# A change to a kernel

A Trainium2 kernel in Tile. Each change is traced through the code before it is run; then its result is given, and at the end why.

## The inputs

From the reference program:

~~~python
D_MODEL = 1024
BATCH = 1
SEQ = 512
DEPTH = 2
D_MIX = D_MODEL
HG_HEADS = 4
HG_DK = 128
HG_DV = 128
HG_W = HG_HEADS * HG_DV
HG_CHUNK = 64
NSA_HEADS = 8
NSA_KV_HEADS = 2
NSA_DH = 64
NSA_G = NSA_HEADS // NSA_KV_HEADS
NSA_W = NSA_HEADS * NSA_DH
KV_W = NSA_KV_HEADS * NSA_DH
CMP_BLOCK = 32
CMP_STRIDE = 16
CMP_HIDDEN = 128
SLC_BLOCK = 64
SLC_TOPK = 16
SLC_Q_BLOCK = 64
WINDOW = 512
Q_BLOCK = 128
FORCE_SCORE = 1e4
ROPE_THETA = 500000.0
ROPE_DIM = NSA_DH // 4
PLE_DIM = 256
RMS_EPS = 1e-6
IN_SPLITS = (HG_W,) * 5 + (NSA_W,) + (KV_W,) * 6 + (3 * NSA_HEADS, NSA_W)
IN_COLS = 5 * HG_W + NSA_W + 6 * KV_W + 3 * NSA_HEADS + NSA_W
MEM_LEN = 256
CONV_WIDTH = 256
CONV_K = 3
RET_HEADS = 4
RET_QK_DIM = 64
RET_V_DIM = 128
RET_CHUNK = 128
RET_QK = RET_HEADS * RET_QK_DIM
RET_V = RET_HEADS * RET_V_DIM
ROPE_BASE = 10000.0
SG_GROUPS = 4
SG_GROUP_DIM = 64
SG_WIDTH = SG_GROUPS * SG_GROUP_DIM
SG_CHUNK = 128
N_BRANCH = 3
XA_HEADS = 4
XA_HEAD_DIM = D_MODEL // XA_HEADS
def setup_inputs(seed=0):
    out = dict(first_inputs(seed))
    for name, value in second_inputs(seed + 1).items():
        if name != "x":
            out[name + "_2"] = value
    return out
def setup_inputs(seed=0):
    import zlib
    import numpy as np
    out = dict(_drawn_inputs(seed))
    spreads = {}
    factors = {'hgrn_onorm_g': 3.812,
     'nsa_qnorm_g': 8.0,
     'nsa_knorm_g': 8.0,
     'cmp_pe': 4.693,
     'ple_norm_g': 4.327,
     'ret_gn_2': 7.25,
     'sg_ln_2': 8.0,
     'norm_xa_2': 8.0,
     'norm_mem_2': 8.0,
     'norm_ffn_2': 2.951,
     'final_norm_2': 2.854}
    for name, (base, spread) in spreads.items():
        noise = np.random.default_rng([zlib.crc32(name.encode()), seed]).standard_normal(out[name].shape)
        drawn = base * np.exp(spread * noise) if base else spread * noise
        out[name] = __import__('jax').numpy.asarray(drawn.astype(out[name].dtype))
    for name, factor in factors.items():
        out[name] = (out[name] * factor).astype(out[name].dtype)
    return out
~~~

## The kernel

This version passes the check below. Parts that the changes do not touch are left out, as marked.

~~~python
import numpy as np
from contextlib import ExitStack
import concourse.bass as bass
import concourse.tile as tile
from concourse import mybir
from concourse._compat import with_exitstack
FT = mybir.dt.float32
FR = mybir.dt.float32r
BF = mybir.dt.bfloat16
U8 = mybir.dt.uint8
AF = mybir.ActivationFunctionType
OP = mybir.AluOpType
AX = mybir.AxisListType.X
# ... lines 14 to 17 left out
TT = 4
# ... lines 19 to 42 left out
        for nm in ("nz", "hgo", "hz"):
# ... lines 44 to 50 left out
        for nm in ("rq", "rk"):
# ... lines 52 to 79 left out
        for nm, c in (("hf", HF), ("hi", HI)):
            for i in range(4):
                out[nm, l, i] = fm(cols(l, c, 512)[i * 256:(i + 1) * 256])
        for nm, c in (("hq", HQ), ("hgo", HGO), ("hz", HZ)):
            for i in range(4):
                out[nm, l, i] = fm(cols(l, c + i * 128))
        for nm, c in (("nq", NQ), ("nz", NZ)):
# ... lines 87 to 89 left out
        for nm, c in (("ksl", KSL), ("kwn", KWN), ("kcm", KCM), ("vcm", VCM)):
# ... lines 91 to 107 left out
        def c2(nm, n, perm=None):
# ... lines 109 to 142 left out
def consts():
# ... lines 144 to 152 left out
    for l, h in enumerate(LEVELS):
        second = (i % (2 * h)) >= h
# ... lines 155 to 215 left out
    for nm, _ in PORDER:
# ... lines 217 to 236 left out
    return np.ascontiguousarray(np.concatenate(out, axis=1))
# ... lines 238 to 285 left out
class Kern:
    def __init__(self, ctx, tc, w, x, p, mem, prm, cst, sgw, rows, out):
# ... lines 288 to 293 left out
        self.sp = pool("small", bufs=1)
# ... lines 295 to 302 left out
    def slot(self, name="a", dt=FT):
        return self.ap.tile([128, 512], dt, name=name, tag="a", bufs=self.NSLOT)
    def yslot(self, name="y", dt=FR):
        return self.ap.tile([128, 512], dt, name=name, tag="a", bufs=self.NSLOT)
    def small(self, shape, name="sm", dt=FT, bufs=8):
# ... lines 308 to 337 left out
    def ahead(self):
        with self.tc.high_priority(offset=None if self.wi else 0):
            self._ahead()
    def _ahead(self):
        self.load_to(self.wi + self.RAW + 1)
        while self.split_i < min(self.dma_i, self.wi + self.HLB):
# ... lines 344 to 346 left out
            if key[0] == "cw1":
                continue
# ... lines 349 to 352 left out
            for o in range(0, n, m):
                c = slice(o, o + m)
                self.nc.scalar.activation(h[:, c], t[:, c], AF.Copy)
# ... lines 356 to 378 left out
    def acc_fm(self, ps, wh, wl, xs, n=T, first=True, last=True):
        mm = self.nc.tensor.matmul
        for k, (xh, xl) in enumerate(xs):
# ... lines 382 to 402 left out
    def lin_tm(self, keys, ncol, xs, ntt=TT):
        mm = self.nc.tensor.matmul
# ... lines 405 to 408 left out
        for key in keys:
            wh, wl = self.chunk(key, ncol)
            for kk in range(wh.shape[1]):
                xh, xl = xs[k]
                for t in range(ntt):
                    s = slice(t * 128, (t + 1) * 128)
# ... lines 415 to 420 left out
    def split(self, src, name="y", scale=None):
        h, lo = self.yslot(name + "h"), self.yslot(name + "l")
        self.nc.scalar.activation(h, src, AF.Copy)
        self.nc.vector.tensor_tensor(lo, src, h.bitcast(FT), op=OP.subtract)
        return h, lo
    def stacked(self, src, name):
        xs = [self.yslot(name) for _ in range(2)]
        for x, (a, b) in zip(xs, (HALVES, HALVES[::-1])):
            self.nc.scalar.activation(x[a], src[a], AF.Copy)
# ... lines 430 to 438 left out
    def warm(self, after):
        self.nc.scalar.activation(self.small([128, 1], "warm", bufs=2), after[:, :1], AF.Sqrt, scale=0.0, bias=self.eps)
    def norm_tile(self, k, m=512):
# ... lines 442 to 445 left out
        for o in range(0, 512, m):
            c = slice(o, o + m)
            nc.scalar.activation(xh[:, c], h[:, c], AF.Copy, scale=g)
            nc.vector.scalar_tensor_tensor(xl[:, c], h[:, c], g, xh[:, c].bitcast(FT), op0=OP.mult, op1=OP.subtract)
        self.xs.append((xh, xl))
    def norm_full(self, k, N):
# ... lines 452 to 455 left out
        self.nc.scalar.activation(xh, t, AF.Copy)
        self.nc.vector.tensor_tensor(xl, t, xh.bitcast(FT), op=OP.subtract)
        return xh, xl
    def sumsq(self, h, first, n, late=False):
# ... lines 460 to 464 left out
        else:
            acc = self.slot("nacc")
            eng = nc.vector if late else nc.gpsimd
            eng.tensor_tensor(acc[:, :n], self.nacc[:, :n], sq[:, :n], op=OP.add)
            self.nacc = acc
    def rsqrt(self, out, ps, scale):
        nc = self.nc
        nc.scalar.activation(out, ps, AF.Sqrt, scale=scale, bias=self.eps[:out.shape[0]])
        nc.vector.reciprocal(out, out)
    def norm_cols(self, acc, n):
# ... lines 475 to 479 left out
        rc = self.small([128, 4, 2], "rc", bufs=3)
# ... lines 481 to 488 left out
    def total(self, ps, sq, ones=None):
        for i, x in enumerate(sq):
            self.nc.tensor.matmul(ps, lhsT=ones or self.ones_r, rhs=x, start=i == 0, stop=i == 1)
    def norm_rows(self, rc, n):
        ps = self.spread([rc[:, t, 0:1] for t in range(n // 128)])
        rs = self.ap.tile([128, 512], FT, name="rs", tag="rs", bufs=2)
        self.nc.scalar.activation(rs[:, :n], ps[:, :n], AF.Copy)
# ... lines 496 to 500 left out
    def start(self):
# ... lines 502 to 504 left out
        nc.scalar.activation(self.small([128, 1], "warm", bufs=2), self.ones[:, :1], AF.Square)
# ... lines 506 to 533 left out
        def load(nm, dt=FT, eng=None):
# ... lines 535 to 553 left out
        nc.vector.tensor_scalar(self.qg, self.P("qg"), 0.125, None, op0=OP.mult)
        self.og = self.cp.tile([128, L], FT, name="og4")
        nc.vector.tensor_scalar(self.og, self.P("onorm"), 0.25, None, op0=OP.mult)
        self.rg = self.cp.tile([128, L * 4], FT, name="rg2")
        nc.vector.tensor_scalar(self.rg, self.P("rgn"), 0.5, None, op0=OP.mult)
    def P(self, nm, l=None):
# ... lines 560 to 565 left out
        for nm, dt in (("lm", FR), ("lt", FR), ("lmask", U8), ("causal", BF), ("cmask", BF)):
            self.load(nm, dt)
        for nm in ("blk2", "ncos", "nsin"):
# ... lines 569 to 571 left out
        for nm in ("rcos", "rsin", "decay", "zeta", "xi", "cd", "tril"):
            self.load(nm)
    def first(self, l):
# ... lines 575 to 596 left out
        self.norm_begin(self.P("ple", l))
        for m in range(8):
# ... lines 599 to 603 left out
            nc.vector.tensor_tensor(self.h[m], ps, self.h[m], op=OP.add)
# ... lines 605 to 608 left out
        self.norm_begin(self.P("norm_g", 1) if l == 0 else self.P("nmix", 0), None)
        def pg(m, ps):
            z = self.evac(ps, N.rs, "pg")
            nc.scalar.activation(z, z, AF.Tanh, scale=0.5)
            if m == 7:
                self.warm(z)
            nc.vector.scalar_tensor_tensor(z, z, 1.0, pp[m], op0=OP.add, op1=OP.mult)
            nc.vector.tensor_tensor(self.h[m], self.h[m], z, op=OP.add)
# ... lines 617 to 622 left out
    def first_fill(self, l, xs, gate):
# ... lines 624 to 626 left out
        st = self.small([128, 6, 4, 2], "qkst", bufs=1)
        self.rq = st
# ... lines 629 to 636 left out
        def norm_out(i):
            e = self.slot("half")
            nc.vector.tensor_copy(e.rearrange("p (t h d) -> p t h d", h=2, d=64),
                                  st[:, 4 + i, :, :, None].to_broadcast([128, 4, 2, 64]))
            ps = self.spread([e[:, t * 128:(t + 1) * 128] for t in range(TT)])
            k = ks[i]
            nc.vector.tensor_tensor(k, k, ps, op=OP.mult)
            nc.scalar.activation(self.kh[:, i], k, AF.Copy)
            nc.vector.tensor_tensor(self.kl[:, i], k, self.kh[:, i].bitcast(FT), op=OP.subtract)
        def gate_in(nm, i):
            ps = yield from lin((nm, l, i), xs)
            t = self.slot("th")
            nc.scalar.activation(t, ps, AF.Tanh, scale=0.5)
            if nm == "hgo":
                nc.gpsimd.tensor_scalar(t, t, 1.0, None, op0=OP.add)
                es.append(t)
                return
            nc.vector.scalar_tensor_tensor(t, t, 1.0, ps, op0=OP.add, op1=OP.mult)
# ... lines 655 to 658 left out
            for c in range(4):
                s = slice(c * 128, (c + 1) * 128)
# ... lines 661 to 670 left out
                self.q1.append(self.split(rs[i], "q1"))
            else:
                ks.append(rs[i])
        for i in range(6):
            ps = yield from lin(("nq", l, i) if i < 4 else (("ksl", "kwn")[i - 4], l), xs)
            sq = self.slot("qsq")
            nc.scalar.activation(sq, ps, AF.Square)
            sqs.append(sq)
            q = self.slot("q")
            g = self.qg[:, l:l + 1] if i < 4 else self.P("kg", l)[:, i - 3:i - 2]
            nc.scalar.activation(q, ps, AF.Copy, scale=g)
            rs.append(self.rope(q))
            if i < 4:
                self.q0.append(q)
            if i:
                norm_in(i - 1)
                rotated(i - 1)
            yield
        small = [lambda: (norm_in(5), rotated(5)), norm_all]
        small += [lambda i=i: norm_out(i) for i in range(2)]
# ... lines 691 to 699 stand in the diff
        big = [(nm, i) for nm in ("nz", "hgo", "hz") for i in range(4)]
        for nm, i in big:
            if (nm, i) == ("hz", 0):
                for k in range(2):
                    s = self.slot("pin")
                    nc.gpsimd.dma_start(s, self.p[l, :, k, :])
                    pin.append(s)
            for _ in gate_in(nm, i):
                if small:
                    small.pop(0)()
                yield
            if small:
                small.pop(0)()
            yield
        for m in self.ple(l, px, 0):
            yield
        self.px = px
    def ple(self, l, px, i):
        wh, wl = self.chunk(("wpp", l, i), 128)
        for m in range(4):
# ... lines 720 to 722 left out
            self.nc.scalar.activation(t, ps, AF.Copy, scale=0.5)
# ... lines 724 to 726 left out
    def hgrn_in(self, l, xs, N):
# ... lines 728 to 732 left out
        for t in range(TT):
            fl = self.slot("fl")
            nc.scalar.activation(fl, pf[t], AF.Copy, scale=N.rc[:, t:t + 1])
# ... lines 736 to 743 left out
        for t in range(TT):
            v = self.slot("V")
            nc.scalar.activation(v, pv[t], AF.Copy, scale=N.rc[:, t:t + 1])
            self.V.append(v)
        pv = self.lin_tm([("vtm", l, i) for i in range(3)], 280, xs)
        self.gth = self.small([128, 4, 24], "gth", bufs=1)
        self.vt = []
        for t in range(TT):
# ... lines 752 to 755 left out
            nc.scalar.activation(self.gth[:, t, :], pv[t][:, 256:280], AF.Tanh, scale=0.5)
# ... lines 757 to 759 left out
        for h, todo in enumerate(((0,), (0, 1), (0, 1), ())):
            ps = self.lin_fm(("hq", l, h), xs)
            self.hq.append(self.slot("hq"))
            with self.tc.high_priority(offset=300):
# ... lines 764 to 766 left out
    def forget(self, l):
# ... lines 768 to 771 left out
        for t in range(TT):
            e = self.slot("ee")
            nc.vector.scalar_tensor_tensor(e, fls[t], -1.0, fls[t], op0=OP.mult, op1=OP.min)
            last = nc.scalar.activation(e, e, AF.Exp)
            ln1.append(e)
        with self.tc.issue_after(last.ins):
            for t in range(TT):
                last = nc.scalar.activation(ln1[t], ln1[t], AF.Ln, bias=1.0)
        self.lf = []
        for t in range(TT):
# ... lines 782 to 784 left out
            with self.tc.issue_after(last.ins):
                e = nc.scalar.activation(fl, fl, AF.Exp)
                if l:
                    e = nc.scalar.activation(lsig, lsig, AF.Exp)
            if l:
                nc.vector.tensor_tensor(fl, fl, omlb, op=OP.mult)
                nc.vector.tensor_tensor(lsig, lsig, omlb, op=OP.mult)
                nc.vector.scalar_tensor_tensor(lsig, lsig, 1e-18, lb, op0=OP.max, op1=OP.add)
            self.lf.append(lsig)
        if l:
            with self.tc.issue_after(e.ins):
                for t in range(TT):
                    nc.scalar.activation(self.lf[t], self.lf[t], AF.Ln)
    def lower_bound(self):
# ... lines 799 to 806 left out
        nc.scalar.activation(e0, e0, AF.Exp)
        nc.scalar.activation(e1, e1, AF.Exp)
        nc.vector.tensor_tensor(mx, e0, e1, op=OP.add)
        nc.vector.reciprocal(mx, mx)
# ... lines 811 to 813 left out
    def hgrn_mix(self, l):
        nc = self.nc
        mm = nc.tensor.matmul
# ... lines 817 to 820 left out
        self.ost = self.small([128, 16], "ost", bufs=1)
# ... lines 822 to 825 left out
        def chunk_in(c):
# ... lines 827 to 830 left out
            for h in range(4):
                s = slice(h * 128, (h + 1) * 128)
# ... lines 833 to 835 left out
            nc.scalar.activation(kq[:, :, :256], pk.rearrange("p (h t) -> p h t", h=2), AF.Copy)
            kd = None
            if c < 3:
# ... lines 839 to 842 left out
                nc.scalar.activation(kd, pw, AF.Exp)
                nc.gpsimd.tensor_tensor(kd, kd, kt, op=OP.mult)
            cs[c] = (lf, kq, kd, self.small([128, 4], "ebl", bufs=2), self.slot("A"), self.slot("qb"))
        def levels(c, p):
            lf, kq, kd, ebl, A, qb = cs[c]
            Es = [self.slot("E").rearrange("p (l h t) -> p l h t", l=2, h=2) for _ in range(4)]
            for half in range(2):
                for h in range(2):
                    s = slice((2 * p + h) * 128, (2 * p + h) * 128 + 128)
# ... lines 852 to 858 left out
                    for k in range(2):
                        nc.scalar.activation(Es[half * 2 + k][:, :, h], pn[:, k * 256:k * 256 + 256].rearrange("p (l t) -> p l t", l=2),
                                             AF.Exp)
                for i, hs in list(enumerate(LEVELS[:-1]))[half * 4:half * 4 + 4]:
                    z = Es[i // 2][:, i % 2].rearrange("p h (b u i) -> p (h b) u i", u=2, i=hs)
                    b0 = kq[:, p, :]
                    src = bass.AP(tensor=b0.tensor, offset=b0.offset,
                                  ap=[list(b0.ap[0]), [2 * hs, 128 // hs], [Q0 + hs, 2], [1, hs]])
                    nc.vector.tensor_tensor(z, z, src, op=OP.mult)
            cum, odd = Es[3][:, 0], Es[3][:, 1]
            q = kq[:, p, Q0:Q0 + 256]
            nc.gpsimd.tensor_copy(ebl[:, 2 * p:2 * p + 2], cum[:, :, 127])
            nc.gpsimd.tensor_tensor(qb[:, p * 256:p * 256 + 256], cum.rearrange("p h t -> p (h t)"), q, op=OP.mult)
            b0 = kq[:, p, 256:]
            dst = bass.AP(tensor=b0.tensor, offset=b0.offset, ap=[list(b0.ap[0]), [320, 2], [32, 2], [1, 32]])
            nc.vector.tensor_tensor(dst, odd.rearrange("p h (g i) -> p h g i", g=2)[:, :, :, :32],
                                    q.rearrange("p (h g i u) -> p h g i u", h=2, g=2, u=2)[:, :, :, :, 1], op=OP.mult)
            return Es
        def scores(c, p, Es):
            lf, kq, kd, ebl, A, qb = cs[c]
            second = lambda a, hs: a.rearrange("p (b u i) -> p b u i", u=2, i=hs)[:, :, 1, :]
            pa, pb, pc = self.xbank("pa"), self.xbank("pb"), self.xbank("pg")
            at = lambda i: (pc, i * 128) if i < 2 else (pa, (i - 2) * 128)
            for h in range(2):
# ... lines 883 to 889 stand in the diff
            a3 = a.rearrange("p (h t) -> p h t", h=2)
            nc.vector.tensor_tensor(a3, pb[:, 64:320].rearrange("p (h t) -> p h t", h=2),
                                    self.ident[:, None, :].to_broadcast([128, 2, 128]), op=OP.mult)
            for i, hs in enumerate(LEVELS[:2]):
                for r in range(0, 128, 2 * hs):
                    src = pc[r:r + hs, i * 128:i * 128 + 128].rearrange("p (h t) -> p h t", h=2)
                    nc.scalar.activation(a3[r:r + hs, :, r + hs:r + 2 * hs], src[:, :, r // 2:r // 2 + hs], AF.Copy)
            f = lambda x, hs: x.rearrange("p (b i) -> p b i", i=hs)
            for i, hs in list(enumerate(LEVELS))[2:-1]:
                nc.vector.copy_predicated(second(a, hs), f(lmask[:, i], hs), f(pa[:, (i - 2) * 128:(i - 1) * 128], hs))
            b0 = pb[:, :]
            src = bass.AP(tensor=b0.tensor, offset=b0.offset, ap=[list(b0.ap[0]), [320, 2], [1, 64]])
            nc.vector.copy_predicated(a.rearrange("p (h b u) -> p h b u", h=2, u=2)[:, :, :, 1],
                                      lmask[:, 6].rearrange("p (h t) -> p h t", h=2), src)
        def chunk_out(c, S):
            lf, kq, kd, ebl, A, qb = cs.pop(c)
            V = self.V[c]
            po = self.xbank("po")
            for h in range(4):
                s = slice(h * 128, (h + 1) * 128)
# ... lines 910 to 916 left out
            for h in range(4):
                s = slice(h * 128, (h + 1) * 128)
# ... lines 919 to 922 left out
            else:
                for h in range(4):
                    s = slice(h * 128, (h + 1) * 128)
                    nc.vector.scalar_tensor_tensor(Sn[:, s], S[:, s], ebl[:, h:h + 1], pd[:, s], op0=OP.mult, op1=OP.add)
# ... lines 927 to 930 left out
        E = {0: levels(0, 0)}
        S = None
        for i, (c, p) in enumerate(units):
# ... lines 934 to 937 left out
            if i < 7:
                E[i + 1] = levels(*units[i + 1])
            self.pump(self.HPUMP[2 * i])
            if p == 0 and c:
                S = chunk_out(c - 1, S)
            scores(c, p, E.pop(i))
# ... lines 944 to 949 left out
    def stat_cols(self, ps, sq, o, rhs):
        n = rhs.shape[1]
        for t in range(TT):
            self.nc.tensor.matmul(ps[:, (o + t) * n:(o + t + 1) * n], lhsT=sq[:, t * 128:(t + 1) * 128], rhs=rhs,
                                  start=True, stop=True)
    def squares(self, ps, st, name):
        o, sq = self.slot(name), self.slot("sq")
        self.nc.scalar.activation(o, ps, AF.Copy)
        for i in range(4):
            s = slice(i * 128, (i + 1) * 128)
            self.nc.scalar.activation(sq[:, s], o[:, s], AF.Square, accum_out=st[:, i:i + 1])
        return o
    def scaled(self, o, r, eng):
        o3 = o.rearrange("p (i e) -> p i e", i=4)
        eng.tensor_tensor(o3, o3, r[:, :, None].to_broadcast([128, 4, 128]), op=OP.mult)
        return o
    def turned(self, o):
        ps = self.xbank("spr")
        for i in range(4):
            s = slice(i * 128, (i + 1) * 128)
            self.nc.tensor.transpose(ps[:, s], o[:, s], self.ident)
        return ps
    def stat_inv(self, ps, n, scale, name):
        r = self.small([128, 16], name, bufs=2)
        self.rsqrt(r[:, :n], ps[:, :n], scale)
        return r
    def spread(self, cols):
        ps = self.xbank("spr")
        for t, c in enumerate(cols):
            c = c if c.shape[1] == 128 else c.to_broadcast([128, 128])
            self.nc.tensor.transpose(ps[:, t * 128:(t + 1) * 128], c, self.ident)
        return ps
    def hgrn_out(self, l, c):
# ... lines 983 to 988 left out
        self.nc.scalar.activation(self.O[c], ps, AF.Copy, scale=self.og[:, l:l + 1])
    ROT = [(i + 8) % 16 if i < 16 else i for i in range(32)]
    ROT2 = [(i + 16) % 32 for i in range(32)]
    def rope(self, q, tab="n", rot=None):
# ... lines 993 to 998 left out
        nc.gpsimd.tensor_tensor(o, o, sh, op=OP.add)
        return o
    def compress(self, l, s, cm):
        nc = self.nc
        mm = nc.tensor.matmul
        pe = self.P("pe", l)[:, s * 32:(s + 1) * 32]
        kk = []
        for x in range(2):
# ... lines 1007 to 1010 left out
            for kv in range(2):
                src = cm[kv * 64:kv * 64 + 64].rearrange("p (b i u) -> p b i u", i=8, u=2)
                for par in range(2):
                    pr = slice(par * 64, par * 64 + 64)
                    b = pe[kv * 64:kv * 64 + 64, x * 16:x * 16 + 16].rearrange("p (i u) -> p i u", u=2)[:, None, :, par]
                    nc.vector.tensor_tensor(t3[pr, kv, :32 - x], src[:, x:, :, par], b.to_broadcast([64, 32 - x, 8]), op=OP.add)
# ... lines 1017 to 1024 left out
        hT, th = self.small([128, 2, 64], "hid", bufs=2), self.small([128, 64], "hth", bufs=2)
        with self.tc.high_priority(offset=300):
            nc.scalar.activation(th, ps[:, :64], AF.Tanh, scale=0.5)
            nc.vector.scalar_tensor_tensor(hT[:, 0], th, 1.0, ps[:, :64], op0=OP.add, op1=OP.mult)
# ... lines 1029 to 1031 left out
        mm(p2[:, :64], lhsT=hT.rearrange("p a c -> p (a c)"), rhs=self.P("cw2", l)[:, s * 64:(s + 1) * 64], start=True, stop=True)
        if s:
            vc = self.small([128, 128], "vc", bufs=1)
            self.vc = [self.small([128, 128], "vc" + x, dt=FR, bufs=1) for x in "hab"]
# ... lines 1036 to 1038 left out
            for i in range(4):
                r = slice(i * 32, i * 32 + 32)
                nc.scalar.activation(vc[r, (i % 2) * 64:(i % 2) * 64 + 64], p2[r, :64], AF.Copy, scale=0.5)
# ... lines 1042 to 1045 left out
        kc = self.small([64, 2, 64], "kc", bufs=1)
        sq = self.small([64, 64], "kcsq", bufs=1)
        r = self.small([64, 2], "kcr", bufs=1)
        with self.tc.high_priority(offset=300):
            nc.scalar.activation(kc[:, 0], p2[:64, :64], AF.Copy, scale=0.5)
            nc.scalar.activation(sq, kc[:, 0], AF.Square, accum_out=r[:, 0:1])
            nc.scalar.activation(r[:, 1:2], r[:, 0:1], AF.Sqrt, scale=1.0 / 64, bias=self.eps[:64])
            nc.vector.reciprocal(r[:, 1:2], r[:, 1:2])
# ... lines 1054 to 1058 left out
        self.kc = self.small([128, 64], "kcT", bufs=2)
        nc.gpsimd.memset(self.kc, 0.0)
        for kv in range(2):
            r, c = slice(kv * 64, kv * 64 + 64), slice(kv * 32, kv * 32 + 32)
            nc.vector.tensor_scalar(self.kc[r, c], p3[r, c], self.P("kg", l)[r, 0:1], None, op0=OP.mult)
    def nsa_cmp(self, t, step):
        nc = self.nc
        mm = nc.tensor.matmul
        ts = slice(t * 128, (t + 1) * 128)
        if step:
            P = self.Pc.pop(0)
            pt = self.xbank("ptc")
            for jj in range(2):
                nc.tensor.transpose(pt[:, jj * 128:jj * 128 + 128], P[:, jj * 128:jj * 128 + 128], self.ident)
            for jj in range(2):
                nc.vector.tensor_copy(self.pc[jj][:, ts], pt[:, jj * 128:jj * 128 + 128])
            return
        if t == 0:
            self.pc = [self.slot("pcT") for _ in range(2)]
            self.Pc = []
        S = self.xbank("Sc")
        mm(S[:, :256].rearrange("p (j c) -> p j c", j=4), lhsT=self.identb,
           rhs=self.c["cmask"][:, None, t * 64:t * 64 + 64].to_broadcast([128, 4, 64]), start=True, stop=False)
        for j in range(4):
            mm(S[:, j * 64:j * 64 + 64], lhsT=self.q0[j][:, ts], rhs=self.kc, start=False, stop=j == 3)
        nm, sm = self.small([128, 8], "cnm", bufs=2), self.small([128, 8], "csm", bufs=2)
        P = self.slot("Pc")
        self.Pc.append(P)
        P3 = P[:, :256].rearrange("p (h c) -> p h c", c=32)
        f = lambda t: t[:, :256].rearrange("p (j h c) -> p j h c", h=2, c=32)
        nc.vector.tensor_tensor(f(P), f(S), self.rq[:, :4, t, :, None].to_broadcast([128, 4, 2, 32]), op=OP.mult)
        nc.vector.tensor_reduce(nm, P3, axis=AX, op=OP.max)
        nc.vector.tensor_scalar(nm, nm, -1e20, None, op0=OP.max)
        nc.vector.tensor_tensor(P3, P3, nm[:, :, None].to_broadcast([128, 8, 32]), op=OP.subtract)
        nc.scalar.activation(P[:, :256], P[:, :256], AF.Exp)
        nc.vector.tensor_reduce(sm, P3, axis=AX, op=OP.add)
        nc.vector.tensor_scalar(sm, sm, 1e-30, 4.0, op0=OP.max, op1=OP.mult)
        nc.vector.reciprocal(sm, sm)
        g = self.gth[:, t, :].rearrange("p (j b h) -> p j b h", b=3, h=2)[:, :, 0, :]
        s3 = sm.rearrange("p (j h) -> p j h", h=2)
        nc.vector.scalar_tensor_tensor(s3, g, 1.0, s3, op0=OP.add, op1=OP.mult)
        nc.vector.tensor_tensor(P3, P3, sm[:, :, None].to_broadcast([128, 8, 32]), op=OP.mult)
    def cmp_split(self):
        nc = self.nc
        pcs, self.pc = self.pc, [self.yslot("pcs") for _ in range(4)]
        for j, x in enumerate(self.pc):
            a, b = HALVES[::1 - j % 2 * 2]
            nc.gpsimd.tensor_copy(x[a], pcs[j // 2][a])
            nc.gpsimd.tensor_tensor(x[b], pcs[j // 2][a], x[a].bitcast(FT), op=OP.subtract)
    def nsa_pairs(self, l, begin):
        nc = self.nc
        mm = nc.tensor.matmul
        po = [None]
        def probs(j, t, bs):
            ts = slice(t * 128, (t + 1) * 128)
            n = 128 * (t + 1)
            nb = len(bs)
            nm, sm = self.small([128, 2, 2], "nm", bufs=4), self.small([128, 2, 2], "sm", bufs=4)
            Ss = [self.xbank("S") for _ in range(2)]
            bb = slice(bs[0], bs[-1] + 1)
            os = [S[:, :nb * n].rearrange("p (b s) -> p b s", b=nb) for S in Ss]
            qh, ql = self.q1[j]
            for i, (x, k) in enumerate(((qh, self.kh), (ql, self.kh), (qh, self.kl))):
                for o, hs in zip(os, HALVES):
                    mm(o, lhsT=x[hs, ts], rhs=k[hs, bb, :n], start=i == 0, stop=False)
            for o in os:
                mm(o[:, :, n - 128:], lhsT=self.identb, rhs=self.c["causal"][:, None, :].to_broadcast([128, nb, 128]),
# ... lines 1126 to 1151 stand in the diff
            PTs = []
            for hd in range(2):
                pt = self.xbank("pt")
                for k, b in enumerate(bs):
                    for i in range(t + 1):
                        s = slice(i * 128, (i + 1) * 128)
# ... lines 1158 to 1164 stand in the diff
                        nc.vector.tensor_copy(PT[:, :m], pt[:, :m])
                PTs.append(PT)
            return PTs
        def values(j, t, bs, PTs):
            ts = slice(t * 128, (t + 1) * 128)
            n = 128 * (t + 1)
            if t == TT - 1 and bs[0] == 0:
                po[0] = self.xbank("no")
            for k, b in enumerate(bs):
                for i in range(t + 1):
                    for hd in range(2):
                        v = self.vt[i][:, b * 128 + hd * 64:b * 128 + hd * 64 + 64]
                        mm(po[0][hd * 64:hd * 64 + 64, ts], lhsT=v, rhs=PTs[hd][:, k * n + i * 128:k * n + (i + 1) * 128],
                           start=t == TT - 1 and b == 0 and i == 0, stop=False)
            if t == 0:
                mm(po[0], lhsT=self.vc[0], rhs=self.pc[j], start=False, stop=False)
                mm(po[0], lhsT=self.vc[1 + j % 2], rhs=self.pc[j], start=False, stop=True)
                O = self.slot("on")
                nc.vector.tensor_tensor(O, po[0], self.nzg[j], op=OP.mult)
                self.yn.append(self.split(O, "y"))
        branches = [((0, 1),), ((0, 1),), ((0,), (1,)), ((0,), (1,))]
        units = [(j, t, bs) for j in range(4) for t in reversed(range(TT)) for bs in branches[t]]
        n = len(units)
        Ps = {}
        with self.tc.manual_schedule(engines={mybir.EngineType.PE}):
            PTs = {}
            for i in range(n + 3):
                if i < n:
                    Ps[i] = probs(*units[i])
                if 0 <= i - 2 < n:
                    PTs[i - 2] = turn(*units[i - 2][1:], Ps.pop(i - 2))
# ... lines 1196 to 1202 left out
    def second(self, l):
# ... lines 1204 to 1208 left out
        for t in range(TT):
            v = self.slot("rv")
            nc.scalar.activation(v, pv[t], AF.Copy, scale=N.rc[:, t:t + 1])
            mu = self.small([128, 4], "rmu", bufs=2)
            v4 = v.rearrange("p (h e) -> p h e", h=4)
            nc.vector.tensor_reduce(mu, v4, axis=AX, op=OP.add)
            nc.vector.scalar_tensor_tensor(v4, mu[:, :, None].to_broadcast([128, 4, 128]), -1.0 / 128, v4,
                                           op0=OP.mult, op1=OP.add)
# ... lines 1217 to 1219 left out
        for t in range(TT):
# ... lines 1221 to 1223 left out
            nc.scalar.activation(v, pv[t][:, :256], AF.Gelu_apprx_tanh, scale=N.rc[:, t:t + 1])
            sv.append(v)
        self.sg_norm(l, sv)
        q = [self.rope(self.evac(self.lin_fm(("rq", l, i), xs), N.rs, "rq"), "r", self.ROT2) for i in range(2)]
# ... lines 1228 to 1234 left out
        def gin(i):
            g = self.evac(self.lin_fm(("g", l, i), xs), N.rs, "g")
            th = self.slot("thg")
            nc.scalar.activation(th, g, AF.Tanh, scale=0.5)
            nc.vector.scalar_tensor_tensor(g, th, 1.0, g, op0=OP.add, op1=OP.mult)
# ... lines 1240 to 1253 left out
        for m in range(8):
# ... lines 1255 to 1257 left out
            for nm in ("ga", "gb", "gc"):
                g = self.evac(self.lin_fm((nm, l, m), xs), N.rs, nm)
                nc.scalar.activation(g, g, AF.Tanh, scale=0.5)
# ... lines 1261 to 1263 left out
            for i, y in enumerate((ya, yb, yc)):
# ... lines 1265 to 1267 left out
                nc.vector.scalar_tensor_tensor(gs[i], gs[i], 1.0, ps, op0=OP.add, op1=OP.mult)
            nc.gpsimd.tensor_tensor(gs[0], gs[0], gs[1], op=OP.add)
            nc.gpsimd.tensor_tensor(gs[0], gs[0], gs[2], op=OP.add)
            ms.append(self.split(gs[0], "mg"))
        xk = self.mem_keys(l, *mem)
        self.norm_begin(self.P("nxa", l))
        for m in range(8):
            ps = self.lin_fm(("wo", l, m), ms)
            nc.vector.scalar_tensor_tensor(self.h[m], ps, 0.5, self.h[m], op0=OP.mult, op1=OP.add)
# ... lines 1277 to 1287 left out
        self.norm_begin(self.P("nffn", l))
        for m in range(8):
# ... lines 1290 to 1294 left out
            nc.vector.tensor_tensor(self.h[m], ps, self.h[m], op=OP.add)
# ... lines 1296 to 1299 left out
        for gi, nf in enumerate(FGROUPS):
# ... lines 1301 to 1309 left out
            if last:
                self.norm_begin(self.P("nmix", 1) if l == 0 else self.prm[:, POFF["final"][0]:POFF["final"][0] + 8])
# ... lines 1312 to 1314 left out
            for m in range(8):
                ps = self.lin_fm(("w2", l, gi, m), ys)
                nc.vector.tensor_tensor(self.h[m], ps, self.h[m], op=OP.add)
# ... lines 1318 to 1320 left out
    def conv(self, l, i, cv):
        nc = self.nc
        cw = self.P("conv", l)
# ... lines 1324 to 1326 left out
        nc.vector.scalar_tensor_tensor(y[:, 1:], z[:, :511], cw[:, 2 + i:3 + i], y[:, 1:], op0=OP.mult, op1=OP.add)
        nc.vector.scalar_tensor_tensor(y[:, 2:], z[:, :510], cw[:, i:1 + i], y[:, 2:], op0=OP.mult, op1=OP.add)
        nc.gpsimd.tensor_tensor(y, y, ab, op=OP.mult)
        return self.split(y, "ya")
    def sg_norm(self, l, sv):
# ... lines 1332 to 1337 left out
        nc.gpsimd.tensor_tensor(self.sgw, self.sgw, self.c["tril"][:, None, :].to_broadcast([128, 4, 128]), op=OP.mult)
        for t in range(TT):
            st = self.small([128, 6], "bns", bufs=2)
            mv = self.small([128, 2], "bnm", bufs=2)
            r = self.small([128, 1], "bnr", bufs=2)
            nc.vector.bn_stats(st, sv[t][:, :256])
            nc.vector.bn_aggr(mv, st)
            nc.scalar.activation(r, mv[:, 1:2], AF.Sqrt, bias=self.eps)
            nc.vector.reciprocal(r, r)
            nc.vector.tensor_scalar(sv[t][:, :256], sv[t][:, :256], mv[:, 0:1], r, op0=OP.subtract, op1=OP.mult)
            nc.gpsimd.tensor_tensor(sv[t][:, :256], sv[t][:, :256], self.sgr[:, 256:], op=OP.mult)
    def sgate(self, l, j, xs, N, sv):
# ... lines 1350 to 1360 left out
        nc.vector.tensor_tensor(t.rearrange("p (n c) -> p n c", n=4), ps.rearrange("p (n c) -> p n c", n=4),
                                b[:, None, :].to_broadcast([128, 4, 128]), op=OP.add)
        nc.gpsimd.tensor_tensor(t, t, u, op=OP.mult)
        return self.split(t, "yc")
    def retention(self, l, q, k, v):
        nc = self.nc
        mm = nc.tensor.matmul
        rd = []
        st = self.small([128, 16], "rst", bufs=1)
        Rs, qxs = [], []
        for j in range(2):
            qx = self.slot("qx")
            xi = self.c["xi"][:, j * 128:(j + 1) * 128]
            nc.gpsimd.tensor_tensor(qx.rearrange("p (n c) -> p n c", n=4), q[j].rearrange("p (n c) -> p n c", n=4),
                                    xi[:, None, :].to_broadcast([128, 4, 128]), op=OP.mult)
            qxs.append(qx)
        def state(j):
            pk = self.xbank("rkt")
            for n in range(3):
                s = slice(n * 128, (n + 1) * 128)
                nc.tensor.transpose(pk[:, s], k[j][:, s], self.ident)
            kt = self.slot("rkT")
            z = self.c["zeta"][:, None, 2 * j:2 * j + 2, None].to_broadcast([128, 3, 2, 64])
# ... lines 1384 to 1393 left out
            for n in range(1, 3):
                a, b = slice((n - 1) * 128, n * 128), slice(n * 128, (n + 1) * 128)
                nc.vector.scalar_tensor_tensor(R[:, b], R[:, a], self.c["cd"][:, j:j + 1], pr[:, b], op0=OP.mult, op1=OP.add)
            Rs.append(R)
        def scores(h):
            j, g = divmod(h, 2)
            gs = slice(g * 64, g * 64 + 64)
            psc = self.xbank("rsc")
            for n in range(4):
                s = slice(n * 128, (n + 1) * 128)
# ... lines 1404 to 1406 left out
            nc.vector.tensor_tensor(sc.rearrange("p (n c) -> p n c", n=4), psc.rearrange("p (n c) -> p n c", n=4),
                                    dec[:, None, :].to_broadcast([128, 4, 128]), op=OP.mult)
            return sc
        def values(h, sc):
            j, g = divmod(h, 2)
            gs = slice(g * 64, g * 64 + 64)
            po = self.xbank("ro")
            for n in range(1, 4):
                s = slice(n * 128, (n + 1) * 128)
                mm(po[:, s], lhsT=qxs[j][gs, s], rhs=Rs[j][gs, (n - 1) * 128:n * 128], start=n == 1, stop=False)
            for n in range(4):
                s = slice(n * 128, (n + 1) * 128)
# ... lines 1419 to 1432 left out
    def mem_prep(self, l):
        nc = self.nc
        g = self.P("nmem", l)
# ... lines 1436 to 1443 left out
        for k in range(4):
# ... lines 1445 to 1448 left out
            for i in range(2):
                s = slice(i * 256, i * 256 + 256)
                gg = g[:, 2 * k + i:2 * k + i + 1]
                nc.scalar.activation(h[:, s], t[:, s], AF.Copy, scale=gg)
# ... lines 1453 to 1458 left out
            else:
                nc.gpsimd.tensor_tensor(acc, acc, sq, op=OP.add)
            if k < 3:
                yield
        nc.gpsimd.tensor_tensor(acc[:, :256], acc[:, :256], acc[:, 256:], op=OP.add)
# ... lines 1464 to 1467 left out
    def mem_keys(self, l, ms, N):
# ... lines 1469 to 1471 left out
        for m in range(8):
            ps = self.lin_fm(("xk", l, m), ms, n=M)
            if m == 0:
                ps0 = ps
                N.to(2)
                continue
            for i, p in ((0, ps0), (1, ps)) if m == 1 else ((m, ps),):
# ... lines 1479 to 1481 left out
                c = slice((i % 2) * 256, (i % 2) * 256 + 256)
                nc.vector.tensor_tensor(t[:, c], p[:, :M], N.rs[:, :M], op=OP.mult)
                nc.scalar.activation(th[:, c], t[:, c], AF.Copy)
# ... lines 1485 to 1487 left out
    def mem_values(self, l, ms, N):
        nc = self.nc
        xv = [[None] * 2 for _ in range(2)]
        for hf in range(2):
            pv = self.lin_tm([("xv", l, hf * 4 + i) for i in range(4)], 512, ms, ntt=2)
            for t in range(2):
                vh, vl = self.yslot("xvh"), self.yslot("xvl")
                nc.scalar.activation(vh, pv[t], AF.Copy, scale=N.rc[:, t:t + 1])
# ... lines 1496 to 1498 left out
    def cross(self, l, N, xk, xv, emit_out):
        nc = self.nc
        mm = nc.tensor.matmul
# ... lines 1502 to 1508 left out
        def probs(h, tp):
            S = self.xbank("xS")
            for u in range(2):
                t = tp * 2 + u
                ts = slice(t * 128, (t + 1) * 128)
# ... lines 1514 to 1519 left out
            nm, sm = self.small([128, 2], "xnm", bufs=4), self.small([128, 2], "xsm", bufs=4)
            nc.vector.tensor_reduce(nm, S.rearrange("p (h m) -> p h m", h=2), axis=AX, op=OP.max, negate=True)
            P = self.slot("xP")
            for u in range(2):
                s = slice(u * 256, u * 256 + 256)
                nc.scalar.activation(P[:, s], S[:, s], AF.Exp, bias=nm[:, u:u + 1], accum_out=sm[:, u:u + 1])
            nc.vector.reciprocal(sm, sm)
            for u in range(2):
                s = slice(u * 256, u * 256 + 256)
                nc.vector.tensor_scalar(P[:, s], P[:, s], sm[:, u:u + 1], None, op0=OP.mult)
            return P
        def flip(h, tp, P):
# ... lines 1532 to 1534 left out
            for i in range(2):
                for u in range(2):
                    nc.tensor.transpose(pt[:, i * 256 + u * 128:i * 256 + u * 128 + 128],
                                        P[:, u * 256 + i * 128:u * 256 + i * 128 + 128], self.ident)
            o = slice(tp * 256, tp * 256 + 256)
            for i, (ph, pl) in enumerate(PTs[h]):
                c = slice(i * 256, i * 256 + 256)
                nc.scalar.activation(ph[:, o], pt[:, c], AF.Copy)
                nc.vector.tensor_tensor(pl[:, o], pt[:, c], ph[:, o].bitcast(FT), op=OP.subtract)
        def values(h, d):
# ... lines 1545 to 1554 left out
            nc.scalar.activation(oh, ps, AF.Copy)
# ... lines 1556 to 1560 left out
        P = {}
        for h in range(4):
            P[0] = probs(h, 0)
            P[1] = probs(h, 1)
# ... lines 1565 to 1574 left out
            flip(h, 0, P[0])
            flip(h, 1, P[1])
# ... lines 1577 to 1580 left out
    def finish(self, key, ys):
        nc = self.nc
        g = self.ng
        for m in range(8 - LATE):
            ps = self.lin_fm(key(m), ys)
            nc.vector.tensor_tensor(self.h[m], ps, self.h[m], op=OP.add)
# ... lines 1587 to 1651 left out
~~~

## The check

Each version is built for the chip and then run in the instruction-level simulator with its race detector on. The run must end, and the outputs must be finite and agree with the reference within bounds. A version can fail by a data race, a semaphore race, a deadlock, NaN or inf, wrong values, a read of memory that it has not written, or a refusal by the build. The simulator fills memory that was never written with NaN and refuses most reads of bytes that still belong to an earlier tile. Tile gives a tile its slot at its first write; tiles of one tag take their slots in the order in which the code first writes them, while other ready work may be reordered; a deadlock over slots is found when the kernel is built.

## Change 1, to the kernel above

~~~diff
--- before.py
+++ after.py
@@ -691,9 +691,9 @@
         def cmp(t):
             if t < TT:
                 self.nsa_cmp(t, 0)
-            if t:
-                self.nsa_cmp(t - 1, 1)
-        small += [lambda t=t: cmp(t) for t in range(TT + 1)]
+            if t > 1:
+                self.nsa_cmp(t - 2, 1)
+        small += [lambda t=t: cmp(t) for t in range(TT + 2)]
         small.append(lambda: self.cmp_split())
         small += [lambda c=c: self.hgrn_out(l, c) for c in range(4)]
         self.gy = []
@@ -883,7 +883,13 @@
                 for i, hs in enumerate(LEVELS[:-1]):
                     t, o = at(i)
                     E = Es[i // 2][:, i % 2, h]
-                    mm(t[:, o + h * 64:o + h * 64 + 64], lhsT=E, rhs=second(E, hs), start=True, stop=True)
+                    if not i:
+                        mm(t[:, o + h * 64:o + h * 64 + 64], lhsT=E, rhs=second(E, hs), start=True, stop=True)
+                        continue
+                    m = max(32, 2 * hs)
+                    for a in range(0, 128, m):
+                        q = o + h * 64 + a // 2
+                        mm(t[a:a + 32, q:q + m // 2], lhsT=E[:, a:a + 32], rhs=second(E[:, a:a + m], hs), start=True, stop=True)
                 mm(pb[:, h * 192:h * 192 + 192], lhsT=kq[:, p, h * 128:h * 128 + 128], rhs=kq[:, p, 256 + h * 192:448 + h * 192],
                    start=True, stop=True)
             a = A[:, p * 256:p * 256 + 256]
@@ -1126,26 +1132,27 @@
                    start=False, stop=True)
             Ps = {}
             rq = self.rq[:, j, t]
-            for hd in range(2):
-                nc.vector.tensor_reduce(nm[:, :nb, hd], Ss[hd][:, :nb * n].rearrange("p (u s) -> p u s", u=nb),
-                                        axis=AX, op=OP.max, negate=True)
-            nc.vector.tensor_tensor(nm[:, :nb], nm[:, :nb], rq[:, None, :].to_broadcast([128, nb, 2]), op=OP.mult)
-            for hd in range(2):
-                P = self.slot("P")
+            with self.tc.high_priority(offset=200):
+                for hd in range(2):
+                    nc.vector.tensor_reduce(nm[:, :nb, hd], Ss[hd][:, :nb * n].rearrange("p (u s) -> p u s", u=nb),
+                                            axis=AX, op=OP.max, negate=True)
+                nc.vector.tensor_tensor(nm[:, :nb], nm[:, :nb], rq[:, None, :].to_broadcast([128, nb, 2]), op=OP.mult)
+                for hd in range(2):
+                    P = self.slot("P")
+                    for i, b in enumerate(bs):
+                        c = slice(i * n, i * n + n)
+                        nc.scalar.activation(P[:, c], Ss[hd][:, c], AF.Exp, scale=rq[:, hd:hd + 1], bias=nm[:, i, hd:hd + 1],
+                                             accum_out=sm[:, i, hd:hd + 1])
+                        Ps[b, hd] = P[:, c]
+                s = sm[:, :nb]
+                nc.vector.tensor_scalar(s, s, 1e-30, 4.0, op0=OP.max, op1=OP.mult)
+                nc.vector.reciprocal(s, s)
+                o = j * 6 + 2 + bs[0] * 2
+                g = self.gth[:, t, o:o + nb * 2].rearrange("p (b h) -> p b h", h=2)
+                nc.vector.scalar_tensor_tensor(s, g, 1.0, s, op0=OP.add, op1=OP.mult)
                 for i, b in enumerate(bs):
-                    c = slice(i * n, i * n + n)
-                    nc.scalar.activation(P[:, c], Ss[hd][:, c], AF.Exp, scale=rq[:, hd:hd + 1], bias=nm[:, i, hd:hd + 1],
-                                         accum_out=sm[:, i, hd:hd + 1])
-                    Ps[b, hd] = P[:, c]
-            s = sm[:, :nb]
-            nc.vector.tensor_scalar(s, s, 1e-30, 4.0, op0=OP.max, op1=OP.mult)
-            nc.vector.reciprocal(s, s)
-            o = j * 6 + 2 + bs[0] * 2
-            g = self.gth[:, t, o:o + nb * 2].rearrange("p (b h) -> p b h", h=2)
-            nc.vector.scalar_tensor_tensor(s, g, 1.0, s, op0=OP.add, op1=OP.mult)
-            for i, b in enumerate(bs):
-                nc.vector.tensor_scalar(Ps[b, 0], Ps[b, 0], sm[:, i, 0:1], None, op0=OP.mult)
-                nc.scalar.activation(Ps[b, 1], Ps[b, 1], AF.Copy, scale=sm[:, i, 1:2])
+                    nc.vector.tensor_scalar(Ps[b, 0], Ps[b, 0], sm[:, i, 0:1], None, op0=OP.mult)
+                    nc.scalar.activation(Ps[b, 1], Ps[b, 1], AF.Copy, scale=sm[:, i, 1:2])
             return Ps
         def turn(t, bs, Ps):
             n = 128 * (t + 1)
@@ -1158,7 +1165,7 @@
                         nc.tensor.transpose(pt[:, k * n + i * 128:k * n + (i + 1) * 128], Ps[b, hd][:, s], self.ident)
                 PT = self.slot("PT")
                 m = len(bs) * n
-                with self.tc.high_priority(offset=100):
+                with self.tc.high_priority(offset=200):
                     if hd:
                         nc.scalar.activation(PT[:, :m], pt[:, :m], AF.Copy)
                     else:
~~~

### Trace

1. The hunks in order.
- Hunk 1 (`cmp`): the transpose step `nsa_cmp(t - 2, 1)` now trails the score step by two, and the list `small` gains one entry. It touches `self.Pc`, the "Pc" slots (tag "a"), and banks "Sc" and "ptc".
- Hunk 2 (`scores`): for levels `i >= 1` the single 128-partition matmul becomes a loop over `a` writing `t[a:a + 32, q:q + m // 2]` of banks `pc` and `pa`. The readers are unchanged.
- Hunk 3 (`probs`): the softmax block goes under `high_priority(offset=200)`, with the same instructions on tags "nm", "sm" and "a".
- Hunk 4 (`turn`): the priority offset of the `PT` evacuation goes from 100 to 200.

2. Hunk 1, run by hand with `TT = 4`. cmp(0) and cmp(1) each append a `P`. cmp(2) appends P2 and pops P0 for `ts` 0. cmp(3) appends P3 and pops P1. cmp(4) pops P2 and cmp(5) pops P3. Each pop matches its `t`, and all four column blocks of `self.pc[jj]` are written before `cmp_split`. One more [128, 512] slot is live at a time; `NSLOT` is left out.

3. Does the longer `small` list still drain? It holds 2 + 2 + 6 + 1 + 4 = 15 entries, against 14 before. The `big` loop has 12 trips, each with one pop after `gate_in` plus one pop per yield inside it. With one inner yield per trip that is at least 24 pops. The yields of `lin` are left out, but the old 14 entries already exceeded the 12 trailing pops, so inner yields exist. The `hgrn_out` entries move one pop later; their consumer in lines 661 to 670 is not printed.

4. The value of `LEVELS`. Its definition is left out, but the printed code bounds it. `Es` has 4 tiles of 2 levels, and `Es[3]` holds `cum, odd`, so `LEVELS[:-1]` has six entries. `lmask[:, 6]` with `u=2` is the last level, with `hs = 1`. `at(5)` gives `pa` offset 384, and 384 + 128 = 512 fills the bank. The readers for `LEVELS[:2]` slice `pc[r:r + hs]` on partitions with `r` stepping `2 * hs`. This fits (64, 32, 16, 8, 4, 2, 1), the halvings of a 128 chunk.

5. Hunk 2, level `i = 1`, `hs = 32`, `m = 64`, bank `pc`, `o = 128`. For `a = 0`, `h = 0`, the output is `pc[0:32, 128:160]`, with `lhsT = E[:, 0:32]` and `rhs` = columns 32:64 of `E`. For `a = 64` the output is `pc[64:96, 160:192]`, with `rhs` = columns 96:128. The reader takes `src = pc[r:r + hs, 128:256]` and `src[:, :, r // 2:r // 2 + hs]`. For `r = 0` that is partitions 0:32, columns 128:160 and 192:224; for `r = 64` it is partitions 64:96, columns 160:192 and 224:256. These are exactly the written blocks, and the values equal those of the old product there. This level is sound.

6. Level `i = 2`, `hs = 16`, `m = 32`, bank `pa`, `o = 0`, `h = 0`. The outputs are `pa[0:32, 0:16]`, `pa[32:64, 16:32]`, `pa[64:96, 32:48]` and `pa[96:128, 48:64]`. For `h = 1` the same blocks sit 64 columns further. Levels 3, 4 and 5 (`hs` = 8, 4, 2) also have `m = 32` and repeat the pattern at `o` = 128, 256, 384. The last trip writes `pa[96:128, 496:512]`, in bounds. On each quadrant only 16 of every 64 columns are written, a quarter of the bank.

7. Are the new matmul operands legal? Outputs start at partitions 0, 32, 64 and 96, with 32 partitions, K = 128 and an fp32 PSUM target. The Trainium skill, "TensorE: Matmul & The Clock Gate", states that the output's start partition is the column tile at 0/32/64/96, and it reports 4×4 packing measured. It also notes a hardware bug on quadrant 3 in the `xbus_sel` table, a field it places on the matmul for trn1 only. The `rhs` is a 3-D pattern of 16 elements, matching `m // 2 = 16`. A refusal at `a = 96` is possible but follows from no printed line.

8. Do the many `start=True` matmuls harm each other? The Trainium skill, "PSUM — Partial Sum Buffer", states that a first matmul clears the written-bits of its bank and quadrants but not the data, and that column tiles may share a bank on disjoint partitions. Every matmul here is a single start-and-stop group and all use the same rows of the array, so nothing accumulates and the written blocks keep their values.

9. Who reads `pa`? The unchanged line is `nc.vector.copy_predicated(second(a, hs), f(lmask[:, i], hs), f(pa[:, (i - 2) * 128:(i - 1) * 128], hs))`. Its source pattern covers all 128 partitions and 128 columns per level. For `i = 2` it names `pa[0:32, 16:64]`, `pa[32:64, 0:16]` and the other off-diagonal blocks. Before the change `mm(t[:, o + h * 64:o + h * 64 + 64], ...)` wrote all of them. Now no instruction writes them under the tile `pa = self.xbank("pa")`, allocated afresh in every `scores` call, and there is no memset.

10. Does the mask close this? `consts` is left out, but a level with `hs <= 16` pairs positions within a block of `2 * hs <= 32`, which lies inside the written diagonal blocks. The mask would therefore keep the stale values out of `A`, and the arithmetic would be right. The mask selects what is written to `a`, though, and does not shrink the source access pattern, which still names three quarters of a bank that this tile never wrote. Those bytes belong to whichever earlier tile used the bank: `first_fill` and `levels` use banks before `scores`, and `scores` runs for eight units with three banks each. The simulator refuses most reads of bytes that still belong to an earlier tile. The access occurs in the first `scores` call on every schedule.

11. Hunk 3. The instructions and their order in the code are the same; only the priority differs. Tile derives its dependencies from tile accesses, so `nm`, `sm` and `P` keep their read-after-write waits. `nm` and `sm` have `bufs=4` and are released inside `probs`. `P` tiles of tag "a" are still first written in code order. Under `manual_schedule` on PE, `turn(i - 2)` follows `probs(i)`, as before. A slot deadlock would need `NSLOT` or the bank count, both left out, and the number of tiles per unit has not grown.

12. Hunk 4. The `PT` copy has the same source `pt[:, :m]` and destination; its priority offset now equals that of the softmax block. No data dependency changes.

13. Weighing. Hunks 1, 3 and 4 alter timing and add one live slot, which leaves a build-time slot deadlock possible but unsupported by printed numbers. The column tile at partition 96 leaves a refusal possible. The certain item is step 9: `copy_predicated` reads the full `pa[:, 0:128]` while only the 32×16 diagonal blocks were written. The change would pass only if the simulator ignored source elements that the mask rejects. The forecast is a refused read of PSUM bytes that `pa` never wrote, met in the first `scores` call of layer 0.

Verdict before the run: it reads memory that it has not written, or goes out of bounds (chance of passing: 17 in 100).

### Result

The version read memory that it had not written, or went out of bounds.

~~~text
RuntimeError: Attempt to read data for psum tensor pa_1154 (id: 38) accessed memory that's potentially conflicting with
  - pn_1080 (line 320, id: 32)
~~~

## Trying a fix

Step 9 found this fault: `pa_1154` is the tile read, and `pn_1080` from line 320 is the earlier bank tile whose bytes the unwritten off-diagonal blocks still hold. The repair can confine each masked read to the written blocks; narrowing `copy_predicated` keeps the smaller matmuls.

~~~diff
--- before.py
+++ after.py
@@ -903,5 +903,11 @@
             f = lambda x, hs: x.rearrange("p (b i) -> p b i", i=hs)
             for i, hs in list(enumerate(LEVELS))[2:-1]:
-                nc.vector.copy_predicated(second(a, hs), f(lmask[:, i], hs), f(pa[:, (i - 2) * 128:(i - 1) * 128], hs))
+                for r in range(0, 128, 32):
+                    for h in range(2):
+                        q = h * 64 + r // 2
+                        d = h * 128 + r
+                        o = (i - 2) * 128 + q
+                        nc.vector.copy_predicated(second(a[r:r + 32, d:d + 32], hs), f(lmask[r:r + 32, i, q:q + 16], hs),
+                                                  f(pa[r:r + 32, o:o + 16], hs))
             b0 = pb[:, :]
             src = bass.AP(tensor=b0.tensor, offset=b0.offset, ap=[list(b0.ap[0]), [320, 2], [1, 64]])
~~~

Each read now names the 32 by 16 block that one matmul wrote, and the mask and destination are cut to match it. Blocks left out should have a zero mask, since pairs stay within 32 positions. Levels 0 and 1 and `pb` already read only written columns. The count grows from 4 to 32 masked copies from `pa` per `scores` call, which can change the schedule; a hidden fault in the other hunks is the main remaining risk. Chance of passing: 87 in 100.

The patched version passed the check.

The pass confirms that reads confined to the written blocks satisfy the check; it was not run on a chip. The patch cures the fault for the check and keeps all four hunks, giving up the single full-height masked copy per level. That the mask is zero elsewhere rests on left-out lines, though the agreeing values support it. Writing the missing blocks of `pa` before the reads would be another place to mend. No run tested a hunk alone.

## Why change 1 failed

The deciding rule is the checker's: most reads of bytes that still belong to an earlier tile are refused, those of `copy_predicated` among them, and a mask over the destination does not exempt the source. Before the change the full-width matmuls protected this read: 4 levels × 2 heads × 64 columns filled the bank.

The Trainium skill, "PSUM — Partial Sum Buffer", states that bytes a matmul does not write keep their old, readable data.

On a chip. Only the checker objects to this; by the code and the pages no harm to the result on a chip follows (not run).

The trace in hindsight. Step 9 decided it, setting the full source pattern against the 32×16 blocks of step 6, and step 10 rightly refused the mask as protection.

The build accepted the output at partition 96 and found no slot deadlock. The patched version keeps the `cmp` and priority changes and passes, so steps 2, 3, 11 and 12 hold in the simulator, as far as a run of all hunks together shows.

Step 4 inferred `LEVELS`, step 3 the yields of `lin`, and step 10 the content of `lmask`, all of which stand in left-out lines. The message does not confirm that the first `scores` call is the failing one.

To carry over. When a matmul's PSUM output is narrowed to sub-blocks, compare the written partitions and columns with the full source pattern of every reader of that tile. A `copy_predicated` mask does not exempt unwritten source bytes from the simulator's check; narrow the read to the written blocks, or write the rest before the read.
